# A change to a kernel

A Trainium2 kernel in Tile for eight cores. Each change is traced through the code before it is run; then its result is given, and at the end why.

## The inputs

From the reference program:

~~~python
D_MODEL = 1024
BATCH = 1
SEQ = 512
DEPTH = 1
GRID_W = 64
CTX_LEN = 256
ATTN_HEADS = 4
ATTN_QK_DIM = 64
ATTN_V_DIM = 2 * ATTN_QK_DIM
ATTN_WIDTH = ATTN_HEADS * ATTN_V_DIM
QKV_WIDTH = 3 * ATTN_WIDTH
AXIS_DIM = ATTN_QK_DIM // 2
ROPE_THETA = 10000.0
Q_BLOCK = 128
POOL_WIDTH = D_MODEL - ATTN_WIDTH
POOL_WINDOWS = (2, 4, 8, 16)
N_POOL_GROUPS = len(POOL_WINDOWS)
POOL_GROUP = POOL_WIDTH // N_POOL_GROUPS
IN_WIDTH = QKV_WIDTH + POOL_WIDTH
N_EXPERTS = 64
TOP_K = 8
N_GROUPS = 8
TOPK_GROUPS = 4
EXPERT_DIM = 256
SHARED_DIM = 256
ROUTED_SCALE = 2.5
EXPERT_BLOCK = 256
EPS = 1e-6
kernel_name = "hybrid_diffattn_pool_moe_dit_layer"
_drawn_inputs = setup_float32
def setup_float32(seed: int = 0) -> dict:
    key = jax.random.key(0)
    ks = jax.random.split(key, 32)
    f32 = jnp.float32
    L, D, E, F, FS = DEPTH, D_MODEL, N_EXPERTS, EXPERT_DIM, SHARED_DIM
    def nrm(k, shape, scale=1.0):
        return jax.random.normal(k, shape, f32) * scale
    def gain(k, shape, s=0.05):
        return 1.0 + s * jax.random.normal(k, shape, f32)
    return {
        "x": nrm(ks[0], (BATCH, SEQ, D)),
        "c": nrm(ks[1], (BATCH, D)),
        "ctx": nrm(ks[2], (BATCH, CTX_LEN, D)),
        "c_ctx": nrm(ks[3], (D,)),
        "w_ada": nrm(ks[4], (L, D, 6 * D), D ** -0.5),
        "b_ada": nrm(ks[5], (L, 6 * D), 0.01),
        "g_pre_mix": gain(ks[6], (L, D)),
        "g_post_mix": gain(ks[7], (L, D)),
        "g_pre_ffn": gain(ks[8], (L, D)),
        "g_post_ffn": gain(ks[9], (L, D)),
        "w_in": nrm(ks[10], (L, D, IN_WIDTH), D ** -0.5),
        "lambda_q1": nrm(ks[11], (L, ATTN_QK_DIM), 0.1),
        "lambda_k1": nrm(ks[12], (L, ATTN_QK_DIM), 0.1),
        "lambda_q2": nrm(ks[13], (L, ATTN_QK_DIM), 0.1),
        "lambda_k2": nrm(ks[14], (L, ATTN_QK_DIM), 0.1),
        "g_subln": gain(ks[15], (L, ATTN_V_DIM)),
        "w_pool": nrm(ks[16], (L, N_POOL_GROUPS, POOL_GROUP, POOL_GROUP), POOL_GROUP ** -0.5),
        "b_pool": nrm(ks[17], (L, POOL_WIDTH), 0.01),
        "pool_scale": gain(ks[18], (L, POOL_WIDTH), 0.1),
        "w_out": nrm(ks[19], (L, D, D), D ** -0.5),
        "w_router": nrm(ks[20], (L, D, E), D ** -0.5),
        "router_bias": nrm(ks[21], (L, E), 0.01),
        "w_e_gate": nrm(ks[22], (L, E, D, F), D ** -0.5),
        "w_e_up": nrm(ks[23], (L, E, D, F), D ** -0.5),
        "w_e_down": nrm(ks[24], (L, E, F, D), F ** -0.5),
        "w_sh_gate": nrm(ks[25], (L, D, FS), D ** -0.5),
        "w_sh_up": nrm(ks[26], (L, D, FS), D ** -0.5),
        "w_sh_down": nrm(ks[27], (L, FS, D), FS ** -0.5),
    }
def setup_float32(seed=0):
    import zlib
    import numpy as np
    out = dict(_drawn_inputs(seed))
    spreads = {}
    factors = {}
    for name, (base, spread) in spreads.items():
        noise = np.random.default_rng([zlib.crc32(name.encode()), seed]).standard_normal(out[name].shape)
        drawn = base * np.exp(spread * noise) if base else spread * noise
        out[name] = __import__('jax').numpy.asarray(drawn.astype(out[name].dtype))
    for name, factor in factors.items():
        out[name] = (out[name] * factor).astype(out[name].dtype)
    return out
def setup_inputs():
    return {k: jnp.asarray(v).astype(jnp.bfloat16) for k, v in setup_float32(0).items()}
~~~

## The kernel

This version passes the check below.

~~~python
import numpy as np
import concourse.bass as bass
import concourse.tile as tile
from concourse import mybir
BF = mybir.dt.bfloat16
F16 = mybir.dt.float16
F32 = mybir.dt.float32
I32 = mybir.dt.int32
U32 = mybir.dt.uint32
ET = mybir.EngineType
ALU = mybir.AluOpType
ACTF = mybir.ActivationFunctionType
AX = mybir.AxisListType
GROUPS = [list(range(8))]
EPS = 1e-6
def input_shard_spec():
    allax = ("core_a", "core_b", "hbm")
    return {
        "w_ada": (None, None, allax),
        "w_pool": (None, ("core_a", "core_b"), "hbm", None),
        "b_pool": (None, ("core_a", "core_b")),
        "pool_scale": (None, ("core_a", "core_b")),
    }
def _rope_table():
    ch = np.arange(64)
    axis, j = ch // 32, ch % 16
    freqs = 10000.0 ** (-np.arange(0, 32, 2, dtype=np.float32) / 32.0)
    t = np.arange(512)
    pos = np.where(axis[:, None] == 0, (t // 64)[None, :], (t % 64)[None, :]).astype(np.float32)
    ang = pos * freqs[j][:, None]
    sign = np.where((ch % 32) < 16, -1.0, 1.0)[:, None]
    return np.concatenate([np.cos(ang), sign * np.sin(ang)], 0).astype(np.float16)
def _bands():
    t = np.arange(512)
    out = []
    for w in (2, 4, 8, 16):
        lo = np.clip(t - w // 2, 0, 512)
        hi = np.clip(t + (w - w // 2), 0, 512)
        m = ((t[None] >= lo[:, None]) & (t[None] < hi[:, None])) / (hi - lo)[:, None] - np.eye(512)
        out.append(m.T)
    m = np.stack(out).reshape(4, 4, 128, 4, 128)
    blocks = [m[:, 0, :, 0], m[:, 1, :, 1], m[:, 3, :, 3], m[:, 0, :, 1], m[:, 1, :, 0]]
    return np.stack(blocks, 2).astype(np.float16)
def _consts():
    p = np.arange(128)
    tri = (p[:, None] < p[None, :]).astype(np.float32)
    iota1 = np.tile(np.arange(128, dtype=np.float32), (128, 1))
    c32 = np.zeros((128, 16), np.float32)
    c32[:, 0] = p
    for t in range(4):
        c32[:, 1 + t] = t * 128 + p - 512
    c32[:, 5:10] = np.array([0, 128, 256, 384, 512], np.float32)
    for q in range(2):
        c32[:, 10 + q] = 2.5 * ((p // 64) == q)
    eye = np.zeros((128, 112), np.float32)
    eye[p, 48 + p % 16] = 1.0
    pair = ((p[:, None] % 64) == (p[None, :] % 64)).astype(np.float32)
    return np.concatenate([tri, iota1, eye], 1).astype(np.float16), c32, pair
def kernel(tc, ins, outs):
    nc = tc.nc
    x, ctx = ins["x"][0], ins["ctx"][0]
    V, S, T, P = nc.vector, nc.scalar, nc.tensor, nc.gpsimd
    rope_d = nc.inline_tensor(_rope_table(), name="ropetab")
    band_d = nc.inline_tensor(_bands(), name="bandtab")
    id_d = nc.inline_tensor(np.eye(128, dtype=np.float16), name="ident16c")
    c16n, c32n, pairn = _consts()
    c16_d = nc.inline_tensor(c16n, name="c16tab")
    c32_d = nc.inline_tensor(c32n, name="c32tab")
    pair_d = nc.inline_tensor(pairn, name="pairtab")
    hxr_d = nc.dram_tensor("hxr_rows", [640, 1024], BF)
    acc_d = nc.dram_tensor("acc_rows", [640, 1024], BF)
    pid = nc.sync.partition_id()
    with tc.sbuf_pool(name="main", bufs=1) as sb, tc.psum_pool(name="psA", bufs=4) as pa, tc.psum_pool(name="psB", bufs=2) as pb:
        def st(shape, dt, name):
            return sb.tile(shape, dt, name=name)
        p1_cm = tc.sbuf_pool(name="ph1", bufs=1)
        p1 = p1_cm.__enter__()
        def st1(shape, dt, name):
            return p1.tile(shape, dt, name=name)
        def rsqrt(out_ap, in_ap, n, nm):
            l = sb.tile(list(out_ap.shape), F32, name="ln" + nm)
            S.activation(out=l[:], in_=in_ap, func=ACTF.Ln, scale=1.0 / n, bias=epsb[0:out_ap.shape[0], :])
            S.activation(out=out_ap, in_=l[:], func=ACTF.Exp, scale=-0.5)
        def mm_ps(shape=(128, 512), dt=F32, name="mm"):
            return pa.tile(list(shape), dt, name=name, tag="mm")
        order = tc.manual_schedule()
        order.__enter__()
        def after(dma, producer):
            tc.add_manual_dep(dma.ins, producer.ins.name, mybir.DependencyInfo(mybir.DependencyClass.Sync, mybir.DependencyReason.DATA), reason="load kept off the DMA rings until then")
        def warm(n, rhs):
            w_ps = mm_ps((128, 512), F32, "warm")
            for _ in range(n):
                T.matmul(w_ps[:], rhs[:, 0:128], rhs, start=True, stop=True)
        S.preload_act_table_set("natural_log_exp_and_others")
        cst = st([16, 128], BF, "cst")
        nc.sync.dma_start(out=cst[0:8, :], in_=ins["c"][0].rearrange("(k p) -> k p", p=128))
        nc.sync.dma_start(out=cst[8:16, :], in_=ins["c_ctx"].rearrange("(k p) -> k p", p=128))
        id16 = st([128, 128], F16, "id16")
        nc.sync.dma_start(out=id16[:], in_=id_d[:, :])
        xt = st1([128, 6, 1024], BF, "xt")
        def load_x(t):
            nc.sync.dma_start(out=xt[:, 2 * t:2 * t + 2, :], in_=x[t * 256:(t + 1) * 256, :].rearrange("(t p) d -> p t d", p=128))
        load_x(0)
        wada = st1([128, 8, 768], BF, "wada")
        wa = ins["w_ada"][0].rearrange("(k p) c -> p k c", p=128)
        for hh in range(4):
            nc.sync.dma_start(out=wada[:, 2 * hh:2 * hh + 2, :], in_=wa[:, 2 * hh:2 * hh + 2, :])
        load_x(1)
        nc.sync.dma_start(out=xt[:, 4:6, :], in_=ctx[:, :].rearrange("(t p) d -> p t d", p=128))
        vst = st1([83, 128], BF, "vst")
        P.dma_start(out=vst[0:48, :], in_=ins["b_ada"][0].rearrange("(k p) -> k p", p=128))
        for n_, nm in enumerate(("g_pre_mix", "g_post_mix", "g_pre_ffn", "g_post_ffn")):
            P.dma_start(out=vst[48 + 8 * n_:56 + 8 * n_, :], in_=ins[nm][0].rearrange("(k p) -> k p", p=128))
        P.dma_start(out=vst[80:81, :], in_=ins["g_subln"][:, :])
        P.dma_start(out=vst[81:82, :], in_=ins["b_pool"][:, :])
        P.dma_start(out=vst[82:83, :], in_=ins["pool_scale"][:, :])
        epsb = st([128, 1], F32, "epsb")
        V.memset(epsb[:], EPS)
        onec = st([128, 1], F32, "onec")
        V.memset(onec[:], 1.0)
        ones_b = st([128, 128], BF, "ones_b")
        V.memset(ones_b[:], 1.0)
        ones_h = st([128, 128], F16, "ones_h")
        V.memset(ones_h[:], 1.0)
        onesf = st([1, 128], F32, "onesf")
        V.memset(onesf[:], 1.0)
        kT = st1([65, 768], F16, "kT")
        V.memset(kT[64:65, :], 1.0)
        M = st([128, 5, 8], F16, "M")
        V.memset(M[:, 4, :], 0.0)
        zt = sb.tile([128, 512], BF, name="zt", tag="hxo")
        V.memset(zt[:], 0.0)
        idb = st([128, 128], BF, "idb")
        V.tensor_copy(out=idb[:], in_=id16[:])
        psc = mm_ps([128, 16], BF)
        T.transpose(psc[:], cst[:], idb[0:16, 0:16])
        ce = st([128, 16], F32, "ce")
        S.activation(out=ce[:], in_=psc[:], func=ACTF.Exp, scale=-1.0)
        V.tensor_scalar(out=ce[:], in0=ce[:], scalar1=1.0, scalar2=None, op0=ALU.add)
        V.reciprocal(out=ce[:], in_=ce[:])
        cs = st([128, 8, 2], F16, "cs")
        V.tensor_tensor(out=cs[:].rearrange("p k v -> p v k"), in0=psc[:].rearrange("p (v k) -> p v k", v=2), in1=ce[:].rearrange("p (v k) -> p v k", v=2), op=ALU.mult)
        ss = st([128, 6], F32, "ss")
        junk = st1([128, 1024], BF, "junk")
        junk2 = st1([128, 1024], BF, "junk2")
        rs = st([128, 6], F32, "rs")
        xn = xt[:].bitcast(F16)
        px = [pb.tile([128, 4, 512], F16, name=f"px{i}", tag="s2") for i in range(2)]
        def norm_pair(t):
            S.activation(out=junk[:], in_=xt[:, t, :], func=ACTF.Square, accum_out=ss[:, t:t + 1])
            V.scalar_tensor_tensor(out=junk2[:], in0=xt[:, t + 1, :], scalar=1.0, in1=xt[:, t + 1, :], op0=ALU.mult, op1=ALU.mult, accum_out=ss[:, t + 1:t + 2])
            if t < 4:
                rsqrt(rs[:, t:t + 2], ss[:, t:t + 2], 1024, f"x{t}")
        def norm_scale(t):
            V.tensor_scalar(out=xn[:, t, :], in0=xt[:, t, :], scalar1=rs[:, t:t + 1], scalar2=None, op0=ALU.mult)
        def x_transposes(t):
            for u in (t, t + 1):
                for k in range(8):
                    T.transpose(px[k // 4][:, k % 4, u * 128:(u + 1) * 128], xn[:, u, k * 128:(k + 1) * 128], id16[:])
        norm_pair(0)
        norm_scale(0)
        norm_scale(1)
        psm = [mm_ps([128, 6, 2], name=f"psm{i}") for i in range(2)]
        for i, ks in enumerate((range(6), range(6, 8))):
            for b in range(6):
                for k in ks:
                    T.matmul(psm[i][:, b, :], wada[:, k, b * 128:(b + 1) * 128], cs[:, k, :], start=(k == ks[0]), stop=(k == ks[-1]))
        mymod = st([128, 12], F32, "mymod")
        V.tensor_copy(out=mymod[:], in_=psm[0][:].rearrange("p b v -> p (b v)"))
        my_i = V.tensor_tensor(out=mymod[:], in0=mymod[:], in1=psm[1][:].rearrange("p b v -> p (b v)"), op=ALU.add)
        x_transposes(0)
        warm(3, xn[:, 0, 0:512])
        allmod = st([128, 8, 12], F32, "allmod")
        with tc.collective(replica_groups=GROUPS, shared_outs=[allmod[:]], sems=1) as cc:
            inc = cc.remote_dma_broadcast_einops(allmod[:], mymod[:], remote_sem=cc.sems[0], repeat="R p f -> S p R f")
            cc.wait_inc(cc.sems[0], inc, acquire=[allmod[:]])
        norm_pair(2)
        norm_scale(2)
        norm_scale(3)
        psv = mm_ps([128, 83], BF)
        T.transpose(psv[:], vst[:], idb[0:83, 0:83])
        vT = st([128, 83], F32, "vT")
        V.tensor_copy(out=vT[:], in_=psv[:])
        x_transposes(2)
        mT = st([128, 48, 2], F32, "mT")
        mT_i = V.tensor_tensor(out=mT[:], in0=allmod[:].rearrange("p r (b v) -> p (r b) v", v=2), in1=vT[:, 0:48].unsqueeze(2).to_broadcast([128, 48, 2]), op=ALU.add)
        gpre, gpost, gpref, gpostf = (vT[:, 48 + 8 * n_:56 + 8 * n_] for n_ in range(4))
        Amix = st([128, 8, 2], F32, "Amix")
        V.scalar_tensor_tensor(out=Amix[:], in0=mT[:, 8:16, :], scalar=1.0, in1=gpre.unsqueeze(2).to_broadcast([128, 8, 2]), op0=ALU.add, op1=ALU.mult)
        norm_pair(4)
        hT = st1([128, 8, 768], F16, "hT")
        warm(3, xn[:, 0, 0:512])
        for k in (4, 0, 5, 1, 6, 2, 3, 7):
            if 4 <= k < 7:
                S.activation(out=hT[:, k, 0:512], in_=px[k // 4][:, k % 4, :], func=ACTF.Identity, scale=Amix[:, k, 0:1], bias=mT[:, k, 0:1])
            else:
                V.tensor_scalar(out=hT[:, k, 0:512], in0=px[k // 4][:, k % 4, :], scalar1=Amix[:, k, 0:1], scalar2=mT[:, k, 0:1], op0=ALU.mult, op1=ALU.add)
        rsqrt(rs[:, 4:6], ss[:, 4:6], 1024, "x4")
        norm_scale(4)
        norm_scale(5)
        win = ins["w_in"][0].rearrange("(k p) c -> p k c", p=128)
        wq = st1([128, 8, 128], BF, "wq")
        wk = st1([128, 8, 128], BF, "wk")
        wvp = st1([128, 8, 192], BF, "wvp")
        ld = nc.sync.dma_start(out=wq[:, :, 0:64], in_=win[:, :, bass.ds(pid * 64, 64)])
        after(ld, my_i)
        nc.sync.dma_start(out=wk[:, :, 0:64], in_=win[:, :, bass.ds(pid * 64 + 512, 64)])
        rope = st1([128, 512], F16, "rope")
        nc.sync.dma_start(out=rope[:], in_=rope_d[:, :])
        nc.sync.dma_start(out=wvp[:, :, 0:128], in_=win[:, :, bass.ds((pid // 2) * 128 + 1024, 128)])
        nc.sync.dma_start(out=wvp[:, :, 128:192], in_=win[:, :, bass.ds(pid * 64 + 1536, 64)])
        band = st1([128, 5, 128], F16, "band")
        nc.sync.dma_start(out=band[:], in_=band_d[bass.ds(pid // 2, 1), :, :].rearrange("o p b n -> p (o b) n"))
        wpl = st1([64, 128], BF, "wpl")
        nc.sync.dma_start(out=wpl[:], in_=ins["w_pool"][0, 0])
        xo_b = st([64, 1024], BF, "xo_b")
        nc.sync.dma_start(out=xo_b[:], in_=x[bass.ds(pid * 64, 64), :])
        lamv = st([1, 4, 64], BF, "lamv")
        wout = sb.tile([128, 8, 1024], BF, name="wout", tag="big")
        wov = ins["w_out"][0].rearrange("(k p) c -> p k c", p=128)
        for hh in range(4):
            nc.sync.dma_start(out=wout[:, 2 * hh:2 * hh + 2, :], in_=wov[:, 2 * hh:2 * hh + 2, :])
        wr = st([128, 8, 64], BF, "wr")
        rb = st([128, 64], BF, "rb")
        c16 = st([128, 368], F16, "c16")
        c32 = st([128, 16], F32, "c32")
        par = st([128, 1], F32, "par")
        nc.sync.dma_start(out=par[:], in_=c32_d[:, bass.ds(pid % 2 + 10, 1)])
        pairm = st([128, 128], F32, "pairm")
        wsgu = sb.tile([128, 2, 8, 256], BF, name="wsgu", tag="sgu")
        wsg, wsu = wsgu[:, 0], wsgu[:, 1]
        wsd = st([128, 2, 1024], BF, "wsd")
        nc.sync.dma_start(out=wsg, in_=ins["w_sh_gate"][0].rearrange("(k p) c -> p k c", p=128))
        nc.sync.dma_start(out=wsu, in_=ins["w_sh_up"][0].rearrange("(k p) c -> p k c", p=128))
        nc.sync.dma_start(out=wsd[:], in_=ins["w_sh_down"][0].rearrange("(k p) c -> p k c", p=128))
        weg, weu, wed = {}, {}, {}
        def alloc_expert(e, alloc):
            weg[e] = alloc([128, 8, 256], BF, f"weg{e}")
            weu[e] = alloc([128, 8, 256], BF, f"weu{e}")
            wed[e] = alloc([128, 2, 1024], BF, f"wed{e}")
        def load_part(e, i, producer=None):
            dst, nm = ((weg, "w_e_gate"), (weu, "w_e_up"), (wed, "w_e_down"))[i]
            i_ = nc.sync.dma_start(out=dst[e][:], in_=ins[nm][0][bass.ds(pid + 8 * e, 1)].rearrange("o (k p) c -> p (o k) c", p=128))
            if producer is not None:
                after(i_, producer)
        def load_expert(e, producer=None):
            for i in range(3):
                load_part(e, i, producer if i == 0 else None)
        for e in range(5):
            alloc_expert(e, st)
        load_expert(0)
        for d_, t0, n_ in ((hxr_d, 512, 2), (acc_d, 0, 4), (acc_d, 256, 6)):
            nc.sync.dma_start(out=d_[t0:t0 + n_ * 64, :].rearrange("(p a) (b c) -> p (a b) c", p=128, c=512) if n_ != 2 else d_[512:640, :].rearrange("p (b c) -> p b c", c=512), in_=zt[:].unsqueeze(1).to_broadcast([128, n_, 512]))
        for w_ in (wq, wk):
            src = w_[:, :, 0:64].rearrange("p k (a h c) -> p k a h c", a=2, h=2)
            dst = w_[:, :, 64:128].rearrange("p k (a h c) -> p k a h c", a=2, h=2)
            for h_ in range(2):
                P.tensor_copy(out=dst[:, :, :, h_, :], in_=src[:, :, :, 1 - h_, :])
        for n_, nm in enumerate(("lambda_q1", "lambda_k1", "lambda_q2", "lambda_k2")):
            P.dma_start(out=lamv[:, n_, :], in_=ins[nm][:, :])
        P.dma_start(out=rb[:], in_=ins["router_bias"][0:1, :].to_broadcast([128, 64]))
        P.dma_start(out=c16[:], in_=c16_d[:, :])
        P.dma_start(out=c32[:], in_=c32_d[:, :])
        P.dma_start(out=pairm[:], in_=pair_d[:, :])
        P.dma_start(out=wr[:], in_=ins["w_router"][0].rearrange("(k p) c -> p k c", p=128))
        qT = st1([65, 512], F16, "qT")
        def proj(w_):
            ps = mm_ps()
            for n_, k in enumerate((4, 0, 5, 1, 6, 2, 3, 7)):
                T.matmul(ps[:], w_[:, k, :], hT[:, k, 0:512], start=(n_ == 0), stop=(n_ == 7))
            return ps
        def rope_apply(ps, o_):
            tmp = p1.tile([128, 512], F16, name="ropetmp", tag="ropetmp", bufs=2)
            V.tensor_tensor(out=tmp[:], in0=ps[:], in1=rope[:], op=ALU.mult)
            V.tensor_tensor(out=o_[0:64, 0:512], in0=tmp[0:64, :], in1=tmp[64:128, :], op=ALU.add)
        psq_ = proj(wq)
        pc = [mm_ps([128, 4, 256], F16, name=f"pc{i}") for i in range(2)]
        for k in range(8):
            for u in (4, 5):
                T.transpose(pc[k // 4][:, k % 4, (u - 4) * 128:(u - 3) * 128], xn[:, u, k * 128:(k + 1) * 128], id16[:])
        rope_apply(psq_, qT)
        psk_ = proj(wk)
        for k in (4, 0, 5, 1, 6, 2, 7, 3):
            if k >= 4:
                V.tensor_scalar(out=hT[:, k, 512:768], in0=pc[k // 4][:, k % 4, :], scalar1=Amix[:, k, 1:2], scalar2=mT[:, k, 1:2], op0=ALU.mult, op1=ALU.add)
            else:
                S.activation(out=hT[:, k, 512:768], in_=pc[k // 4][:, k % 4, :], func=ACTF.Identity, scale=Amix[:, k, 1:2], bias=mT[:, k, 1:2])
        rope_apply(psk_, kT)
        v16 = st1([128, 6, 128], F16, "v16")
        p16 = st1([128, 4, 64], F16, "p16")
        def vproj(j):
            n_ = 192 if j < 4 else 128
            ps = mm_ps([128, 192])
            for k in range(8):
                T.matmul(ps[:, 0:n_], hT[:, k, j * 128:(j + 1) * 128], wvp[:, k, 0:n_], start=(k == 0), stop=(k == 7))
            S.copy(out=v16[:, j, :], in_=ps[:, 0:128])
            if j < 4:
                S.copy(out=p16[:, j, :], in_=ps[:, 128:192])
        negm = st([128, 4], F32, "negm")
        dg = st1([128, 4, 128], F16, "dg")
        def rowmax_mm(t):
            ps = pb.tile([128, 1024], F32, name="s2", tag="s2")
            T.matmul(ps[:, 0:512], qT[0:64, t * 128:(t + 1) * 128], kT[0:64, 0:512], start=True, stop=True)
            T.matmul(ps[:, 512:768], qT[0:64, t * 128:(t + 1) * 128], kT[0:64, 512:768], start=True, stop=True)
            return ps
        def rowmax_red(t, ps):
            V.tensor_reduce(out=negm[:, t:t + 1], in_=ps[:, 0:768], axis=AX.X, op=ALU.max, negate=True)
            if t < 3:
                S.activation(out=dg[:, t, :], in_=id16[:], func=ACTF.Copy, scale=negm[:, t:t + 1])
            else:
                V.tensor_scalar(out=dg[:, t, :], in0=id16[:], scalar1=negm[:, t:t + 1], scalar2=None, op0=ALU.mult)
        psk2 = mm_ps([64, 256])
        for n_, k in enumerate((4, 0, 5, 1, 6, 2, 7, 3)):
            T.matmul(psk2[:], wk[:, k, 0:64], hT[:, k, 512:768], start=(n_ == 0), stop=(n_ == 7))
        S.copy(out=kT[0:64, 512:768], in_=psk2[:])
        def max_row(t0, t1):
            psr = mm_ps()
            w_ = slice(t0 * 128, t1 * 128)
            T.matmul(psr[64:65, w_], ones_h[:, 0:1], dg[:, t0:t1, :].rearrange("p t q -> p (t q)"), start=True, stop=True)
            S.copy(out=qT[64:65, w_], in_=psr[64:65, w_])
        m0 = rowmax_mm(0)
        m1 = rowmax_mm(1)
        rowmax_red(0, m0)
        rowmax_red(1, m1)
        vproj(0)
        m2 = rowmax_mm(2)
        rowmax_red(2, m2)
        vproj(1)
        m3 = rowmax_mm(3)
        max_row(0, 2)
        rowmax_red(3, m3)
        vproj(2)
        max_row(2, 4)
        pT = st1([128, 6, 512], F16, "pT")
        pz = st1([128, 512], F16, "pz")
        def sT(jj):
            ps = pb.tile([128, 2, 512], F32, name="sT", tag="s2")
            for j in (2 * jj, 2 * jj + 1):
                T.matmul(ps[:, j % 2, :], kT[:, j * 128:(j + 1) * 128], qT[:], start=True, stop=True)
            S.activation(out=pT[:, 2 * jj:2 * jj + 2, :], in_=ps[:], func=ACTF.Exp, scale=0.125)
        def pv(jj):
            for j in (2 * jj, 2 * jj + 1):
                T.matmul(psO[:], v16[:, j, :], pT[:, j, :], start=(j == 0), stop=(j == 5))
                if j == 1:
                    V.tensor_tensor(out=pz[:], in0=pT[:, 0, :], in1=pT[:, 1, :], op=ALU.add)
                elif 1 < j < 4:
                    V.tensor_tensor(out=pz[:], in0=pz[:], in1=pT[:, j, :], op=ALU.add)
        send = st1([128, 8, 128], F16, "send")
        pbias = st([128, 1], F32, "pbias")
        V.scalar_tensor_tensor(out=pbias[:], in0=vT[:, 81:82], scalar=0.5, in1=vT[:, 82:83], op0=ALU.mult, op1=ALU.mult)
        sT(0)
        sT(1)
        vproj(3)
        psD = mm_ps([64, 512])
        for b in range(4):
            bl = [(b - 1, 3)] * (b > 0) + [(b, 0 if b == 0 else 2 if b == 3 else 1)] + [(b + 1, 4)] * (b < 3)
            for n_, (t, i) in enumerate(bl):
                T.matmul(psD[:, b * 128:(b + 1) * 128], p16[:, t, :], band[:, i, :], start=(n_ == 0), stop=(n_ == len(bl) - 1))
        dT = st1([64, 512], F16, "dT")
        V.tensor_copy(out=dT[:], in_=psD[:])
        sT(2)
        vproj(4)
        psO = mm_ps()
        pv(0)
        psY = mm_ps()
        T.matmul(psY[:], wpl[:], dT[:], start=True, stop=True)
        V.tensor_scalar(out=send[:, :, 64:128], in0=psY[:].rearrange("p (s t) -> p s t", s=8), scalar1=vT[:, 82:83], scalar2=pbias[:], op0=ALU.mult, op1=ALU.add)
        vproj(5)
        pv(1)
        psZ = mm_ps()
        T.matmul(psZ[:], ones_h[:], pz[:], start=True, stop=False)
        for j in (4, 5):
            T.matmul(psZ[:], ones_h[:], pT[:, j, :], start=False, stop=(j == 5))
        pv(2)
        zr = st1([128, 512], F32, "zr")
        lt = st([1, 2, 64], F32, "lt")
        lv = lamv[:].rearrange("o (a b) d -> o a b d", b=2)
        V.tensor_tensor(out=lt[:], in0=lv[:, :, 0, :], in1=lv[:, :, 1, :], op=ALU.mult)
        ls = st([1, 2], F32, "ls")
        V.tensor_reduce(out=ls[:], in_=lt[:], axis=AX.X, op=ALU.add)
        for h_ in range(2):
            cs_ = slice(h_ * 256, (h_ + 1) * 256)
            S.activation(out=zr[:, cs_], in_=psZ[:, cs_], func=ACTF.Ln)
            S.activation(out=zr[:, cs_], in_=zr[:, cs_], func=ACTF.Exp, scale=-1.0)
            send_i = V.tensor_tensor(out=send[:, 4 * h_:4 * h_ + 4, 0:64], in0=psO[:, cs_].rearrange("p (s t) -> p s t", s=4), in1=zr[:, cs_].rearrange("p (s t) -> p s t", s=4), op=ALU.mult)
        le = st([1, 2], F32, "le")
        S.activation(out=le[:], in_=ls[:], func=ACTF.Exp)
        ll = st([1, 1], F32, "ll")
        V.scalar_tensor_tensor(out=ll[:], in0=le[:, 1:2], scalar=-0.2, in1=le[:, 0:1], op0=ALU.add, op1=ALU.subtract)
        recv = st([128, 8, 128], F16, "recv")
        with tc.collective(replica_groups=GROUPS, shared_outs=[recv[:]], sems=1) as cc:
            inc = cc.remote_dma_broadcast_einops(recv[:], send[:], remote_sem=cc.sems[0], rearrange="R p S f -> S p R f")
            cc.wait_inc(cc.sems[0], inc, acquire=[recv[:]])
        load_expert(1, send_i)
        load_expert(2)
        load_expert(3)
        load_part(4, 0)
        psl = mm_ps([128, 1])
        T.matmul(psl[:], onesf[:], ll[:], start=True, stop=True)
        nlam = st([128, 1], F32, "nlam")
        V.tensor_copy(out=nlam[:], in_=psl[:])
        xo = st([128, 8, 64], BF, "xo")
        psx = mm_ps([128, 8, 64], BF)
        for k in range(8):
            T.transpose(psx[:, k, :], xo_b[:, k * 128:(k + 1) * 128], idb[0:64, 0:64])
        V.tensor_copy(out=xo[:], in_=psx[:])
        ga32 = st([128, 8], F32, "ga32")
        V.scalar_tensor_tensor(out=ga32[:], in0=mT[:, 16:24, 0], scalar=1.0, in1=gpost, op0=ALU.mult, op1=ALU.mult)
        gf32 = st([128, 8], F32, "gf32")
        V.scalar_tensor_tensor(out=gf32[:], in0=mT[:, 40:48, 0], scalar=1.0, in1=gpostf, op0=ALU.mult, op1=ALU.mult)
        Af = st([128, 8], F32, "Af")
        V.scalar_tensor_tensor(out=Af[:], in0=mT[:, 32:40, 0], scalar=1.0, in1=gpref, op0=ALU.add, op1=ALU.mult)
        gsub = st([128, 1], F32, "gsub")
        V.tensor_scalar(out=gsub[:], in0=vT[:, 80:81], scalar1=0.8, scalar2=None, op0=ALU.mult)
        dgf = sb.tile([128, 8, 128], F16, name="dgf", tag="tf", bufs=2)
        idf = st([128, 128], F32, "idf")
        V.tensor_copy(out=idf[:], in_=id16[:])
        for k in range(8):
            V.tensor_scalar(out=dgf[:, k, :], in0=id16[:], scalar1=gf32[:, k:k + 1], scalar2=None, op0=ALU.mult)
        psgf = mm_ps([128, 512], name="gfr")
        for h_ in range(2):
            T.matmul(psgf[h_ * 64:(h_ + 1) * 64, :], ones_h[:, 0:64], dgf[:, h_ * 4:(h_ + 1) * 4, :].rearrange("p k d -> p (k d)"), start=True, stop=True)
        gfr = st([128, 512], F32, "gfr")
        S.copy(out=gfr[:], in_=psgf[:])
        warm(3, pT[:, 0, :])
        p1_cm.__exit__(None, None, None)
        p2_cm = tc.sbuf_pool(name="ph2", bufs=1)
        p2 = p2_cm.__enter__()
        def st2(shape, dt, name):
            return p2.tile(shape, dt, name=name)
        for e in range(5, 8):
            alloc_expert(e, st2)
        GU = [pb.tile([128, 2, 512], F32, name=f"GU{f}", tag="s2") for f in range(2)]
        Hc = [p2.tile([128, 2, 512], F16, name=f"Hc{i}") for i in range(2)]
        for f in range(2):
            S.activation(out=GU[f][:].rearrange("p a n -> p (a n)"), in_=onec[:].to_broadcast([128, 1024]), func=ACTF.Copy, scale=0.0)
        rv = recv[:].rearrange("p (h i) f -> p h i f", i=2)
        a = st([128, 4, 64], F32, "a")
        a_i = V.scalar_tensor_tensor(out=a[:], in0=rv[:, :, 1, 0:64], scalar=nlam[:], in1=rv[:, :, 0, 0:64], op0=ALU.mult, op1=ALU.add)
        asq = st([128, 4, 64], BF, "asq")
        V.tensor_tensor(out=asq[:], in0=a[:], in1=a[:], op=ALU.mult)
        aT = st([128, 8, 64], F16, "aT")
        V.tensor_tensor(out=aT[:, 4:8, :], in0=rv[:, :, 0, 64:128], in1=rv[:, :, 1, 64:128], op=ALU.add)
        psa = mm_ps([128, 256])
        T.matmul(psa[:], ones_b[:], asq[:].rearrange("p h t -> p (h t)"), start=True, stop=True)
        ra = st([128, 256], F32, "ra")
        rsqrt(ra[:], psa[:], 128, "a")
        psy = mm_ps([128, 8, 64])
        for d in range(8):
            for k in range(4, 8):
                T.matmul(psy[:, d, :], wout[:, k, d * 128:(d + 1) * 128], aT[:, k, :], start=(d == 0 and k == 4), stop=False)
        V.scalar_tensor_tensor(out=aT[:, 0:4, :], in0=a[:], scalar=gsub[:], in1=ra[:].rearrange("p (h t) -> p h t", h=4), op0=ALU.mult, op1=ALU.mult)
        for d in range(8):
            for k in range(4):
                T.matmul(psy[:, d, :], wout[:, k, d * 128:(d + 1) * 128], aT[:, k, :], start=False, stop=(d == 7 and k == 3))
        def bcd(v):
            return v[:].unsqueeze(2).to_broadcast([128, 8, 64])
        def bct(v):
            return v[:].unsqueeze(1).to_broadcast([128, 8, 64])
        def rms(src_ap, nm):
            sq = sb.tile([128, 8, 64], BF, name="sq" + nm, tag="sq")
            S.activation(out=sq[:], in_=src_ap, func=ACTF.Square)
            psn = mm_ps([128, 64])
            for k in range(8):
                T.matmul(psn[:], ones_b[:], sq[:, k, :], start=(k == 0), stop=(k == 7))
            r = st([128, 64], F32, "r" + nm)
            rsqrt(r[:], psn[:], 1024, nm)
            return r
        r1 = rms(psy[:], "1")
        t1 = sb.tile([128, 8, 64], F32, name="t1", tag="tf", bufs=2)
        V.tensor_tensor(out=t1[:], in0=psy[:], in1=bcd(ga32), op=ALU.mult)
        x1 = st([128, 8, 64], F32, "x1")
        V.tensor_tensor(out=t1[:], in0=t1[:], in1=bct(r1), op=ALU.mult)
        V.tensor_tensor(out=x1[:], in0=t1[:], in1=xo[:], op=ALU.add)
        r2 = rms(x1[:], "2")
        t2 = sb.tile([128, 8, 64], F32, name="t2", tag="tf", bufs=2)
        V.tensor_tensor(out=t2[:], in0=x1[:], in1=bcd(Af), op=ALU.mult)
        V.tensor_tensor(out=t2[:], in0=t2[:], in1=bct(r2), op=ALU.mult)
        hx = st([128, 8, 64], F16, "hx")
        V.tensor_tensor(out=hx[:], in0=t2[:], in1=mT[:, 24:32, 0:1].to_broadcast([128, 8, 64]), op=ALU.add)
        psr2 = mm_ps([128, 64])
        for k in range(8):
            for h_ in range(2):
                T.matmul(psr2[h_ * 64:(h_ + 1) * 64, :], hx[:, k, :], wr[:, k, :], start=(k == 0), stop=(k == 7))
        psh = mm_ps([128, 512], F16)
        for k in range(8):
            T.transpose(psh[(k // 4) * 64:(k // 4) * 64 + 64, (k % 4) * 128:(k % 4) * 128 + 128], hx[:, k, :], id16[:])
        hxrow = sb.tile([128, 512], BF, name="hxrow", tag="hxo")
        V.tensor_copy(out=hxrow[:], in_=psh[:])
        with tc.collective(replica_groups=GROUPS, shared_outs=[hxr_d[0:512, :]], sems=1) as cc:
            inc = 0
            for h_ in range(2):
                inc += cc.remote_dma_broadcast_einops(hxr_d[0:512, h_ * 512:(h_ + 1) * 512], hxrow[h_ * 64:(h_ + 1) * 64, :], remote_sem=cc.sems[0], repeat="R p d -> S (R p) d")
            cc.wait_inc(cc.sems[0], inc, acquire=[hxr_d[0:512, :]])
        psg = mm_ps([128, 4, 64], name="shp")
        for a_, w_ in enumerate((wsg, wsu)):
            for f in range(2):
                for k in range(8):
                    T.matmul(psg[:, a_ * 2 + f, :], w_[:, k, f * 128:(f + 1) * 128], hx[:, k, :], start=(k == 0), stop=(k == 7))
        ex = st([128, 64], F32, "ex")
        S.activation(out=ex[:], in_=psr2[:], func=ACTF.Exp, scale=-1.0)
        sc = st([128, 64], F32, "sc")
        S.activation(out=ex[:], in_=ex[:], func=ACTF.Ln, bias=onec[:])
        S.activation(out=sc[:], in_=ex[:], func=ACTF.Exp, scale=-1.0)
        bi = st([128, 64], F32, "bi")
        V.tensor_tensor(out=bi[:], in0=sc[:], in1=rb[:], op=ALU.add)
        g8 = st([128, 8, 8], F32, "g8")
        for g in range(8):
            V.max(out=g8[:, g, :], in_=bi[:, g * 8:(g + 1) * 8])
        gs = st([128, 8], F32, "gs")
        V.tensor_tensor(out=gs[:], in0=g8[:, :, 0], in1=g8[:, :, 1], op=ALU.add)
        gt = st([128, 8], F32, "gt")
        V.max(out=gt[:], in_=gs[:])
        pen = st([128, 8], F32, "pen")
        V.tensor_scalar(out=pen[:], in0=gs[:], scalar1=gt[:, 3:4], scalar2=-1e30, op0=ALU.is_lt, op1=ALU.mult)
        mb = st([128, 8, 8], F32, "mb")
        V.tensor_tensor(out=mb[:], in0=bi[:].rearrange("p (g e) -> p g e", g=8), in1=pen[:].unsqueeze(2).to_broadcast([128, 8, 8]), op=ALU.add)
        et = st([128, 8], F32, "et")
        V.max(out=et[:], in_=mb[:].rearrange("p g e -> p (g e)"))
        gw = st([128, 64], F32, "gw")
        wsum = st([128, 1], F32, "wsum")
        V.scalar_tensor_tensor(out=gw[:], in0=mb[:].rearrange("p g e -> p (g e)"), scalar=et[:, 7:8], in1=sc[:], op0=ALU.is_ge, op1=ALU.mult, accum_out=wsum[:])
        wrec = st([128, 1], F32, "wrec")
        V.reciprocal(out=wrec[:], in_=wsum[:])
        G = st([128, 8, 8], F16, "G")
        G_i = V.tensor_scalar(out=G[:].rearrange("p s e -> p e s"), in0=gw[:].rearrange("p (e s) -> p e s", e=8), scalar1=wrec[:], scalar2=par[:], op0=ALU.mult, op1=ALU.mult)
        Gr = st([128, 8, 8], F16, "Gr")
        with tc.collective(replica_groups=GROUPS, shared_outs=[Gr[:]], sems=1) as cc:
            inc = cc.remote_dma_broadcast_einops(Gr[:], G[:], remote_sem=cc.sems[0], rearrange="R p S f -> S p R f")
            cc.wait_inc(cc.sems[0], inc, acquire=[Gr[:]])
        hsh = st([128, 2, 64], F16, "hsh")
        sgs = st([128, 2, 64], F32, "sgs")
        S.activation(out=sgs[:], in_=psg[:, 0:2, :], func=ACTF.Silu)
        V.tensor_tensor(out=hsh[:], in0=psg[:, 2:4, :], in1=sgs[:], op=ALU.mult)
        psx1 = mm_ps([128, 512], name="x1r")
        for k in range(8):
            T.transpose(psx1[(k // 4) * 64:(k // 4) * 64 + 64, (k % 4) * 128:(k % 4) * 128 + 128], x1[:, k, :], idf[:])
        x1r = st([128, 512], F32, "x1r")
        x1r_i = V.tensor_copy(out=x1r[:], in_=psx1[:])
        load_part(4, 1, x1r_i)
        load_part(4, 2)
        load_part(5, 0)
        Gp = Gr[:].rearrange("p (t i) e -> p t i e", i=2)
        Gt = st([128, 4, 8], F32, "Gt")
        Gt_i = V.tensor_tensor(out=Gt[:], in0=Gp[:, :, 0, :], in1=Gp[:, :, 1, :], op=ALU.add)
        Mt = st([128, 4, 8], F16, "Mt")
        V.tensor_scalar(out=M[:, 0:4, :], in0=Gt[:], scalar1=0.0, scalar2=None, op0=ALU.is_gt)
        V.tensor_tensor(out=Mt[:], in0=M[:, 0:4, :], in1=c32[:, 1:5].unsqueeze(2).to_broadcast([128, 4, 8]), op=ALU.mult)
        psp = mm_ps([128, 5, 8], name="psp")
        T.matmul(psp[:].rearrange("p t e -> p (t e)"), c16[:, 0:128], M[:].rearrange("p t e -> p (t e)"), start=True, stop=False)
        for t in range(4):
            T.matmul(psp[:, t + 1:5, :], ones_h[:], M[:, t:t + 1, :].to_broadcast([128, 4 - t, 8]), start=False, stop=(t == 3))
        s0 = st([128, 4, 8], F32, "s0")
        pi = st([128, 4, 8], I32, "pi")
        V.tensor_copy(out=pi[:], in_=psp[:, 0:4, :])
        V.tensor_scalar(out=pi[:], in0=pi[:], scalar1=127, scalar2=None, op0=ALU.bitwise_and)
        V.tensor_copy(out=s0[:], in_=pi[:])
        cni = st([1, 8], I32, "cni")
        V.tensor_scalar(out=cni[:], in0=psp[0:1, 4, :], scalar1=1.0, scalar2=None, op0=ALU.max)
        def counts(*engines):
            return nc.values_load_multi_w_load_instructions(cni[0:1, :], engines=list(engines), min_val=0, max_val=512, skip_runtime_bounds_check_because="a count of 512 tokens, clamped to at least 1")[1]
        Sel = p2.tile([128, 8, 4, 128], F16, name="Sel", tag="XT", bufs=2)
        psV = mm_ps([128, 8, 8], name="psV")
        idx = st([128, 8, 4], U32, "idx")
        wS = st([128, 8, 4], F32, "wS")
        isz = st([128, 8, 4], F32, "isz")
        BW = st([128, 4, 8, 2, 4], F16, "BW")
        def sel(e):
            for t in range(4):
                V.tensor_scalar(out=Sel[:, e, t, :], in0=c16[:, 128:256], scalar1=s0[:, t, e:e + 1], scalar2=None, op0=ALU.is_equal)
        def slots(e):
            for t in range(4):
                T.matmul(psV[:, e, :], Sel[:, e, t, :], BW[:, t, e].rearrange("p a b -> p (a b)"), start=(t == 0), stop=(t == 3))
        def index(e0, e1):
            es = slice(e0, e1)
            V.tensor_scalar(out=isz[:, es], in0=psV[:, es, 0:4], scalar1=0.0, scalar2=c32[:, 0:1], op0=ALU.is_equal, op1=ALU.mult)
            V.scalar_tensor_tensor(out=idx[:, es], in0=psV[:, es, 0:4], scalar=512.0, in1=isz[:, es], op0=ALU.add, op1=ALU.add)
            return V.tensor_copy(out=wS[:, es], in_=psV[:, es, 4:8])
        sel(0)
        p0 = st([128, 4, 8], F32, "p0")
        V.tensor_tensor(out=p0[:], in0=psp[:, 0:4, :], in1=s0[:], op=ALU.subtract)
        J4 = st([128, 32, 4], F16, "J4")
        V.tensor_tensor(out=J4[:], in0=p0[:].rearrange("p t e -> p (t e)").unsqueeze(2).to_broadcast([128, 32, 4]), in1=c32[:, 5:9].unsqueeze(1).to_broadcast([128, 32, 4]), op=ALU.is_equal)
        BWv = BW[:].rearrange("p t e a j -> p (t e) a j")
        V.tensor_tensor(out=BWv[:, :, 0, :], in0=J4[:], in1=Mt[:].rearrange("p t e -> p (t e)").unsqueeze(2).to_broadcast([128, 32, 4]), op=ALU.mult)
        V.tensor_tensor(out=BWv[:, :, 1, :], in0=J4[:], in1=Gt[:].rearrange("p t e -> p (t e)").unsqueeze(2).to_broadcast([128, 32, 4]), op=ALU.mult)
        def gather(dst, e, j):
            P.indirect_dma_start(dst, None, hxr_d[:, :], bass.IndirectOffsetOnAxis(ap=idx[:, e, j:j + 1], axis=0))
        sgt = [sb.tile([128, 512], F32, name=f"sgc{f}", tag="tf", bufs=2) for f in range(2)]
        for f in range(2):
            P.memset(sgt[f][:], 0.0)
        Xg, XTt = {}, {}
        XgB = sb.tile([128, 4, 1024], BF, name="XgB", tag="sgu")
        def nest(n_, fn, then=None):
            with tc.If(n_ > 128) as arm:
                fn(1)
                if then is not None:
                    then()
                with tc.If(n_ > 256):
                    fn(2)
                    with tc.If(n_ > 384):
                        fn(3)
            if then is not None:
                with arm.Else():
                    then()
        def stage_g(e):
            for j in range(2):
                Xg[e, j] = p2.tile([128, 1024], BF, name=f"Xg{e}_{j}", tag="Xg", bufs=8)
                Xg[e, 2 + j] = XgB[:, e % 3 if j == 0 else 3, :]
            gather(Xg[e, 0][:], e, 0)
        def stage_gx(e):
            nest(nP[e], lambda j: gather(Xg[e, j][:] if j < 2 else Xg[e, j], e, j))
        def stage_t(e, base=True, extra=True, then=None):
            if base:
                XTt[e] = p2.tile([128, 8, 512], BF, name=f"XT{e}", tag="XT", bufs=2)
            def one(j):
                pt = mm_ps([128, 8, 128], BF, name="xtp")
                for k in range(8):
                    T.transpose(pt[:, k, :], Xg[e, j][:, k * 128:(k + 1) * 128], idb[:])
                xt_i = V.tensor_copy(out=XTt[e][:, :, j * 128:(j + 1) * 128], in_=pt[:])
                if j == 0 and e < 5:
                    load_part(*((5, 1), (5, 2), (6, 0), (6, 1), (6, 2))[e], xt_i)
            if base:
                one(0)
            if extra:
                nest(nT[e], one, then)
        def stage_gu(e, f):
            for a_, w_ in enumerate((weg[e], weu[e])):
                for k in range(8):
                    T.matmul(GU[f][:, a_, :].shape_from_register(shn[e]), w_[:, k, f * 128:(f + 1) * 128], XTt[e][:, k, :].shape_from_register(shn[e]), start=(k == 0), stop=(k == 7))
        def stage_h(e, f):
            sg = sgt[f]
            S.activation(out=sg[:].shape_from_register(shs[e]), in_=GU[f][:, 0, :].shape_from_register(shs[e]), func=ACTF.Silu)
            V.tensor_tensor(out=Hc[e % 2][:, f, :], in0=GU[f][:, 1, :], in1=sg[:], op=ALU.mult)
        def stage_d(e, then=None):
            prev = []
            def one(j):
                Y = p2.tile([128, 1024], BF, name="Y", tag="Y" if j == 0 else "Yx", bufs=3 if j == 0 else 2)
                for n_ in range(2):
                    py = mm_ps(name="py")
                    for f in range(2):
                        T.matmul(py[:], Hc[e % 2][:, f, j * 128:(j + 1) * 128], wed[e][:, f, n_ * 512:(n_ + 1) * 512], start=(f == 0), stop=(f == 1))
                    if n_ == 0:
                        S.activation(out=Y[:, 0:512], in_=py[:], func=ACTF.Identity, scale=wS[:, e, j:j + 1])
                    else:
                        y_i = V.tensor_scalar(out=Y[:, 512:1024], in0=py[:], scalar1=wS[:, e, j:j + 1], scalar2=None, op0=ALU.mult)
                if j == 0 and e < 3:
                    load_part(7, e, y_i)
                sc_ = P.indirect_dma_start(acc_d[:, :], bass.IndirectOffsetOnAxis(ap=idx[:, e, j:j + 1], axis=0), Y[:], None, compute_op=ALU.add)
                for p_ in prev:
                    tc.declare_no_dep(sc_.ins, p_.ins, reason="chunks of one expert hold distinct tokens, and only its last chunk has unfilled slots")
                prev.append(sc_)
            one(0)
            nest(nn[e], one, then)
        warm(5, weg[0][:, 0:2, :].rearrange("p a b -> p (a b)"))
        slots(0)
        sel(1)
        index(0, 1)
        stage_g(0)
        slots(1)
        sel(2)
        index(1, 2)
        stage_g(1)
        nP = counts(ET.Pool)
        nT = counts(ET.PE, ET.DVE)
        nn = counts(ET.PE, ET.Activation, ET.Pool, ET.DVE)
        shn = [T.shape_register(e) for e in range(8)]
        for e in range(8):
            T.move_shape([shn[e]], [[(1, nn[e])]])
        shs = [S.shape_register(e) for e in range(8)]
        for e in range(8):
            S.move_shape([shs[e]], [[(1, nn[e])]])
        slots(2)
        sel(3)
        slots(3)
        sel(4)
        ix_i = index(2, 4)
        stage_gx(0)
        stage_gx(1)
        stage_g(2)
        slots(4)
        warm(1, weg[0][:, 0:2, :].rearrange("p a b -> p (a b)"))
        sel(5)
        stage_t(0)
        slots(5)
        stage_gu(0, 0)
        sel(6)
        slots(6)
        sel(7)
        slots(7)
        index(4, 8)
        stage_gx(2)
        stage_g(3)
        stage_gx(3)
        for e in range(8):
            if e + 4 < 8:
                stage_g(e + 4)
                stage_gx(e + 4)
            if e == 0:
                stage_t(1)
                stage_gu(0, 1)
                stage_h(0, 0)
            elif e + 1 < 8:
                stage_h(e - 1, 1)
                stage_t(e + 1, then=lambda: stage_gu(e, 0))
                stage_h(e, 0)
                stage_d(e - 1, then=lambda: stage_gu(e, 1))
            else:
                stage_h(6, 1)
                stage_gu(7, 0)
                stage_gu(7, 1)
                stage_h(7, 0)
                stage_h(7, 1)
                stage_d(6)
        big = sb.tile([128, 2, 4, 512], BF, name="big", tag="big")
        eyeb = st([128, 112], BF, "eyeb")
        cc_cm = tc.collective(replica_groups=GROUPS, shared_outs=[big[:]], sems=4)
        cc = cc_cm.__enter__()
        stage_d(7)
        S.preload_act_table_set("natural_log_exp_and_others")
        psf = mm_ps([128, 512], name="fin")
        for h_ in range(2):
            for f in range(2):
                T.matmul(psf[h_ * 64:(h_ + 1) * 64, :], hsh[:, f, :], wsd[:, f, h_ * 512:(h_ + 1) * 512], start=(f == 0), stop=False)
        accv = acc_d[0:512, :]
        V.tensor_copy(out=eyeb[:], in_=c16[:, 256:368])
        warm = mm_ps([128, 512], name="warm")
        for _ in range(22):
            T.matmul(warm[:], idb[:], wed[7][:, 0, 0:512], start=True, stop=True)
        pieces = [(h_, g2) for g2 in range(2) for h_ in range(2)]
        incs = []
        for i, (h_, g2) in enumerate(pieces):
            src = acc_d[0:512, h_ * 512:(h_ + 1) * 512].rearrange("(s g p) d -> s g p d", s=8, g=4)[:, 2 * g2:2 * g2 + 2]
            incs.append(cc.remote_dma_broadcast_einops(big[:, h_, 2 * g2:2 * g2 + 2, :], src, remote_sem=cc.sems[i], rearrange="R S g p d -> S (R p) g d"))
        for i, (h_, g2) in enumerate(pieces):
            cc.wait_inc(cc.sems[i], incs[i], acquire=[big[:, h_, 2 * g2:2 * g2 + 2, :]])
        cc_cm.__exit__(None, None, None)
        for h_, g2 in pieces:
            for g in (2 * g2, 2 * g2 + 1):
                T.matmul(psf[h_ * 64:(h_ + 1) * 64, :], eyeb[:, 48 - 16 * g:112 - 16 * g], big[:, h_, g, :], start=False, stop=(g == 3))
        mj = sb.tile([128, 512], BF, name="mj", tag="sq")
        mss = st([128, 1], F32, "mss")
        S.activation(out=mj[:], in_=psf[:], func=ACTF.Square, accum_out=mss[:])
        t3 = sb.tile([128, 512], F32, name="t3", tag="tf", bufs=2)
        V.tensor_tensor(out=t3[:], in0=psf[:], in1=gfr[:], op=ALU.mult)
        psq = mm_ps([128, 1], name="psq")
        T.matmul(psq[:], pairm[:], mss[:], start=True, stop=True)
        r3 = st([128, 1], F32, "r3")
        rsqrt(r3[:], psq[:], 1024, "3")
        orow = sb.tile([128, 512], BF, name="orow", tag="hxo")
        V.scalar_tensor_tensor(out=orow[:], in0=t3[:], scalar=r3[:], in1=x1r[:], op0=ALU.mult, op1=ALU.add)
        oall = sb.tile([128, 2, 8, 512], BF, name="oall", tag="big")
        oall = oall[:, 0]
        with tc.collective(replica_groups=GROUPS, shared_outs=[oall], sems=2) as cc:
            incs = [cc.remote_dma_broadcast_einops(oall[h_ * 64:(h_ + 1) * 64], orow[h_ * 64:(h_ + 1) * 64, :], remote_sem=cc.sems[h_], repeat="R p f -> S p R f") for h_ in range(2)]
            for h_ in range(2):
                cc.wait_inc(cc.sems[h_], incs[h_], acquire=[oall[h_ * 64:(h_ + 1) * 64]])
        for h_, eng in enumerate((nc.sync, nc.scalar)):
            eng.dma_start(out=outs[0][0].rearrange("(r p) d -> p r d", p=64)[:, :, h_ * 512:(h_ + 1) * 512], in_=oall[h_ * 64:(h_ + 1) * 64])
        order.__exit__(None, None, None)
        p2_cm.__exit__(None, None, None)
~~~

## The check

Each version is built for the chip and then run in the instruction-level simulator with its race detector on. The run must end, and the outputs must be finite and agree with the reference within bounds. A version can fail by a data race, a semaphore race, a deadlock, NaN or inf, wrong values, a read of memory that it has not written, or a refusal by the build. The simulator fills memory that was never written with NaN and refuses most reads of bytes that still belong to an earlier tile. Tile gives a tile its slot at its first write; tiles of one tag take their slots in the order in which the code first writes them, while other ready work may be reordered; a deadlock over slots is found when the kernel is built.

## Change 1, to the kernel above

~~~diff
--- before.py
+++ after.py
@@ -559,7 +559,7 @@
         V.tensor_scalar(out=cni[:], in0=psp[0:1, 4, :], scalar1=1.0, scalar2=None, op0=ALU.max)
         def counts(*engines):
             return nc.values_load_multi_w_load_instructions(cni[0:1, :], engines=list(engines), min_val=0, max_val=512, skip_runtime_bounds_check_because="a count of 512 tokens, clamped to at least 1")[1]
-        Sel = p2.tile([128, 8, 4, 128], F16, name="Sel", tag="XT", bufs=2)
+        Sel = sb.tile([128, 8, 4, 128], F16, name="Sel", tag="big")
         psV = mm_ps([128, 8, 8], name="psV")
         idx = st([128, 8, 4], U32, "idx")
         wS = st([128, 8, 4], F32, "wS")
@@ -678,15 +678,17 @@
         stage_gx(0)
         stage_gx(1)
         stage_g(2)
+        stage_t(0)
         slots(4)
-        warm(1, weg[0][:, 0:2, :].rearrange("p a b -> p (a b)"))
         sel(5)
-        stage_t(0)
         slots(5)
         stage_gu(0, 0)
         sel(6)
+        stage_t(1)
         slots(6)
         sel(7)
+        stage_gu(0, 1)
+        stage_h(0, 0)
         slots(7)
         index(4, 8)
         stage_gx(2)
@@ -697,9 +699,7 @@
                 stage_g(e + 4)
                 stage_gx(e + 4)
             if e == 0:
-                stage_t(1)
-                stage_gu(0, 1)
-                stage_h(0, 0)
+                continue
             elif e + 1 < 8:
                 stage_h(e - 1, 1)
                 stage_t(e + 1, then=lambda: stage_gu(e, 0))
~~~

### Trace

1. The diff by hunk.
 - `Sel` moves from pool `p2`, tag `XT` (bufs=2), to `sb`, tag `big` (bufs=1). Shape and dtype stay the same.
 - `stage_t(0)` moves ahead of `slots(4)`, and `warm(1, ...)` goes. This touches tags `XT`, `mm` and the PE/DVE queues.
 - `stage_t(1)`, `stage_gu(0, 1)` and `stage_h(0, 0)` move ahead of the loop, among `slots(6)`, `sel(7)` and `slots(7)`.
 - The loop's `e == 0` arm becomes `continue`.

2. Space. `wout` is 8·1024·2 = 16384 B per partition, `oall` is 2·8·512·2 = 16384, `big` is 2·4·512·2 = 8192 and `Sel` is 8·4·128·2 = 8192. Tag `big` stays at 16384. An `XT` tile is 8·512·2 = 8192, equal to the old `Sel`, so two `XT` slots remain 16384. Nothing grows.

3. Does `Sel` overlay a live `wout`? The first write is `sel(0)`. The last `wout` reads are the `psy` matmuls with `k in range(4)`. `psy` feeds `rms`, `x1`, `hx`, the router and `M`, from which `s0` comes, and `sel(0)` reads `s0`. The slot is free by data flow, and Tile also waits on the release. Closed.

4. Does `big` overlay a live `Sel`? Creation order in the tag is `wout`, `Sel`, `big`, `oall`. `Sel` is last read in `slots(7)`, which precedes the loop. `big` is named as `shared_outs` after the loop, so peers write it only after that collective is entered. Its predecessor in the slot is again a tile read by PE, as `wout` was. `oall` follows the last `eyeb` matmul as before. No cycle: `slots(7)` needs nothing from `big`.

5. `XT` slots by hand. `XT0` takes one slot at the first copy in `stage_t(0)`, and `XT1` takes the other in `stage_t(1)`. `XT2`, in iteration e=1, needs `XT0` released. Its last reader is `stage_gu(0, 1)`, now before the loop. `XT3` needs `XT1`, whose readers are `gu(1,0)` and `gu(1,1)` in iteration e=1, before `stage_t(3)` at e=2. `XT7` waits on `XT5` likewise. No write waits on a later reader.

6. `mm` banks. `psV` holds one of four from `slots(0)` to `index(4, 8)`. In that span `stage_t(0)` and `stage_t(1)` now write up to four `xtp` tiles each. Would strict rotation meet `psV`? The old span had `warm` plus four `xtp`, five tiles past a held `psV` with four slots, so rotation would already have stuck; slots come from a free pool. Each `xtp` is freed by its own `V.tensor_copy`, leaving three usable. `xtp` is 8·128·2 = 2048 B, one bank. Closed.

7. Queue order for a deadlock.
 - PE: t(0), slots 4, slots 5, gu(0,0), t(1), slots 6, gu(0,1), slots 7.
 - DVE: t(0) copies, sel 5, sel 6, t(1) copies, sel 7, the h(0,0) multiply, index(4,8).
 Every wait points backwards in the written order: slots 5 needs sel 5, slots 6 needs sel 6, slots 7 needs sel 7, and h(0,0) needs gu(0,0). Pool's `stage_gx(2)` follows index(4,8). No loop.

8. Are the inputs of the early stages written? `stage_g(0)`, `stage_g(1)`, `stage_gx(0)` and `stage_gx(1)` precede both transposes. `nT` and `shn` are loaded earlier. `XgB` chunk 3 is shared: `gather(1,3)` precedes `stage_t(0)`, but this needs counts above 384 and the order is unchanged. `stage_gx(2)` and `stage_gx(3)` now come after `stage_t(1)`, which only lengthens the gap between the read and `XgB` reuse. `Xg` has eight slots for experts 0 to 3, and `stage_g(4)` follows `stage_t(0)`.

9. Does `psV` survive interleaving? Each `slots(e)` runs its four matmuls to `t == 3` without another group in that bank. The PSUM page says `first_mm` clears bits, not data, so finished columns hold. `xtp` and `GU` lie in other banks.

10. `stage_gu(0, 1)` writes `GU[1]`, whose zeroing by ScalarE is earlier. `stage_h(0, 0)` reads `GU[0]`, `sgt[0]` (memset by Pool) and writes `Hc[0][:, 0]`; `Hc[0][:, 1]` comes from `stage_h(0, 1)` at e=1, before `stage_d(0)`. `XT0` columns read are bounded by `nn[0]`, and chunks up to that count are copied.

11. The `continue` comes after `stage_g(4)` and `stage_gx(4)`, so those still run. `load_part(5, 1)` and `load_part(5, 2)` fire once each in the same order. The removed `warm(1, ...)` writes a scratch bank nobody reads.

12. No fault found. The riskiest access is `sel(0)` writing into the slot of `wout`, and then `big` arriving remotely over `Sel`. It is closed by `s0` depending on `psy`, and by `slots(7)` standing before the collective on `big`. The forecast is a pass.

Verdict before the run: it passes the check (chance of passing: 90 in 100).

### Result

The version passed the check.

## Why change 1 passed

A near version deadlocked:

~~~text
concourse.bass_interp.DeadlockException: Deadlock detected!
Tile XT1_1211 (needed by I-1221, InstTensorCopy from kernel.py::620) is waiting for a slot of tag 'XT' of pool 'ph2' (bufs=2); all of that tag's slots are held by Sel_922, XT0_1142.
If the tiles on a line above must be live at the same time, raise bufs= for their tag or give some of them another tag.
Core 0, ins I-1222, InstDMACopy from kernel.py::243 deadlocked waiting for instruction I-1221, InstTensorCopy from kernel.py::620 to complete in instruction I-1222
Core 0, ins I-1223, BassTileConditionalBlock from kernel.py::595 deadlocked waiting for instruction I-1221, InstTensorCopy from kernel.py::620 to start in instruction I-1223
[cut]
~~~

From that version to this one:

~~~diff
--- before.py
+++ after.py
@@ -560,5 +560,5 @@
         def counts(*engines):
             return nc.values_load_multi_w_load_instructions(cni[0:1, :], engines=list(engines), min_val=0, max_val=512, skip_runtime_bounds_check_because="a count of 512 tokens, clamped to at least 1")[1]
-        Sel = p2.tile([128, 8, 4, 128], F16, name="Sel", tag="XT", bufs=2)
+        Sel = sb.tile([128, 8, 4, 128], F16, name="Sel", tag="big")
         psV = mm_ps([128, 8, 8], name="psV")
         idx = st([128, 8, 4], U32, "idx")
@@ -679,8 +679,7 @@
         stage_gx(1)
         stage_g(2)
+        stage_t(0)
         slots(4)
-        warm(1, weg[0][:, 0:2, :].rearrange("p a b -> p (a b)"))
         sel(5)
-        stage_t(0)
         slots(5)
         stage_gu(0, 0)
~~~

The fragile place is the slot of `XT1`. Tag `XT` has `bufs=2`, and `stage_t(1)` now stands before `slots(6)`, `sel(7)` and `slots(7)`, which still write or read `Sel`. The near version kept `Sel` in that tag. Its message says `XT1_1211` waits while the slots are held by `Sel_922` and `XT0_1142`. `Sel` is released only after `slots(7)`, and `sel(7)` follows the `XT1` copy on VectorE. `XT0` is held for `stage_gu(0, 1)`, also later in the written order under `tc.manual_schedule()`. Neither holder can finish first, so the build stops. The waiting copy I-1221 is likely `xt_i = V.tensor_copy(...)`.

`Sel = sb.tile([128, 8, 4, 128], F16, name="Sel", tag="big")` leaves both `XT` slots to `XT0` and `XT1`. The kernel before the change kept `Sel` in `XT` safely because its `stage_t(1)` came in the loop, after `slots(7)`.

The new home is free in time: `wout` has its last read in the `psy` matmuls, on which `s0` and so `sel(0)` depend, and `big` is written after `slots(7)`. The rule is the message's: a tile waits until a slot of its tag is released.

On a chip. No chip run of this version is shown, and a pass in the simulator leaves that open.

The trace in hindsight. Step 5 decided it by giving `XT0` and `XT1` one slot each, and steps 3 and 4 made the new home of `Sel` safe. The trace did not state that `Sel` in `XT` would have blocked `XT1`, and step 12 ranked the overlay of `wout` above it.

Step 8 is false in "only lengthens the gap between the read and `XgB` reuse": for expert 1 the order reverses. Before the change `stage_gx(2)` preceded `stage_t(1)`, so chunk 3 could be gathered over before that read; now it follows.

Step 6's "rotation would already have stuck" is an inference about the builder. The pass shows no slot deadlock in `mm`. Counts above 384 for experts 0 and 1 together, which share chunk 3, are not run as far as printed.

To carry over. When a stage that allocates from a small tag is moved earlier, list the tiles holding that tag's slots at its first write and, where they fill all of the tag's slots, check that at least one of them has its last reader before it in the written order.
